# A change to a kernel

A Trainium2 kernel in raw Bass for eight cores. Each change is traced through the code before it is run; then its result is given, and at the end why.

## The inputs

From the reference program:

~~~python
D_MODEL = 1024
BATCH = 2
SEQ = 8192
DEPTH = 1
CHUNK = 64
N_LEFT_CHUNKS = 8
BAND = (N_LEFT_CHUNKS + 1) * CHUNK
MIX_WIDTH = D_MODEL
CONV_WIDTH = MIX_WIDTH // 2
ATTN_WIDTH = MIX_WIDTH - CONV_WIDTH
HEAD_DIM = 64
N_HEADS = ATTN_WIDTH // HEAD_DIM
CONV_KERNEL = 31
MAX_REL = 128
D_FF = 2816
FFN_CONV_KERNEL = 3
IN_COLS = 2 * CONV_WIDTH + 3 * ATTN_WIDTH
EPS = 1e-6
NEG_INF = -1e30
kernel_name = "chunk_causal_conformer_hybrid_block"
def setup_inputs(seed: int = 0) -> dict:
    key = jax.random.key(seed)
    ks = jax.random.split(key, 20)
    L = DEPTH
    nrm = jax.random.normal
    f32 = jnp.float32
    return {
        "x": nrm(ks[0], (BATCH, SEQ, D_MODEL), f32),
        "norm_mix_pre": 1.0 + 0.05 * nrm(ks[1], (L, D_MODEL), f32),
        "w_in": nrm(ks[2], (L, D_MODEL, IN_COLS), f32) * D_MODEL ** -0.5,
        "conv_dw_w": nrm(ks[3], (L, CONV_KERNEL, CONV_WIDTH), f32) * CONV_KERNEL ** -0.5,
        "conv_dw_b": 0.01 * nrm(ks[4], (L, CONV_WIDTH), f32),
        "conv_ln_g": 1.0 + 0.05 * nrm(ks[5], (L, CONV_WIDTH), f32),
        "conv_ln_b": 0.01 * nrm(ks[6], (L, CONV_WIDTH), f32),
        "rel_bias": 0.5 * nrm(ks[7], (L, N_HEADS, 2 * MAX_REL + 1), f32),
        "w_out": nrm(ks[8], (L, MIX_WIDTH, D_MODEL), f32) * MIX_WIDTH ** -0.5,
        "norm_mix_post": 1.0 + 0.05 * nrm(ks[9], (L, D_MODEL), f32),
        "norm_ffn_pre": 1.0 + 0.05 * nrm(ks[10], (L, D_MODEL), f32),
        "w_up": nrm(ks[11], (L, D_MODEL, 2 * D_FF), f32) * D_MODEL ** -0.5,
        "ffn_dw_w": nrm(ks[12], (L, FFN_CONV_KERNEL, 2 * D_FF), f32) * FFN_CONV_KERNEL ** -0.5,
        "ffn_dw_b": 0.01 * nrm(ks[13], (L, 2 * D_FF), f32),
        "w_down": nrm(ks[14], (L, D_FF, D_MODEL), f32) * D_FF ** -0.5,
        "norm_ffn_post": 1.0 + 0.05 * nrm(ks[15], (L, D_MODEL), f32),
    }
~~~

## The kernel

This version passes the check below. Parts that the changes do not touch are left out, as marked.

~~~python
import numpy as np
from contextlib import ExitStack
import concourse.bass as bass
import concourse.mybir as mybir
from concourse.bass_utils import run_bass_kernel_spmd
F32 = mybir.dt.float32
BF16 = mybir.dt.bfloat16
AF = mybir.ActivationFunctionType
ALU = mybir.AluOpType
D = 1024
NT = 21
NQ = 17
QC = NQ * 128
OWN = 2048
DFF = 2816
NH = 130
EPS = 1e-6
DEBUG = False
class Sched:
    def __init__(self, nc, es):
        self.nc = nc
        self.es = es
        self.eng = {"pe": nc.tensor, "act": nc.scalar, "dve": nc.vector,
                    "pool": nc.gpsimd, "sp": nc.sync}
        self.sem = {e: es.enter_context(nc.semaphore("s_" + e)) for e in self.eng}
        self.cnt = {e: 0 for e in self.eng}
        self.known = {e: {} for e in self.eng}
        self.res = {}
        self.dsem = {}
        self.ninst = {e: 0 for e in self.eng}
    def _need(self, e, tok, out):
        if tok is None:
            return
        sem, name, val, peng = tok
        if peng == "pe" and e == "pe":
            return
        if self.known[e].get(name, 0) >= val:
            return
        cur = out.get(name)
        if cur is None or cur[2] < val:
            out[name] = tok
    def _emit_waits(self, e, need):
        for name, tok in need.items():
            self.eng[e].wait_ge(tok[0], tok[2])
            self.known[e][name] = tok[2]
    def _deps(self, e, reads, writes):
        need = {}
        for r in reads:
            st = self.res.get(r)
            if st is not None:
                self._need(e, st["w"], need)
        for w in writes:
            st = self.res.get(w)
            if st is not None:
                self._need(e, st["w"], need)
                for t in st["r"].values():
                    self._need(e, t, need)
        self._emit_waits(e, need)
    def _record(self, tok, reads, writes):
        for r in reads:
            st = self.res.setdefault(r, {"w": None, "r": {}})
            cur = st["r"].get(tok[1])
            if cur is None or cur[2] < tok[2]:
                st["r"][tok[1]] = tok
        for w in writes:
            self.res[w] = {"w": tok, "r": {}}
    def op(self, e, fn, reads=(), writes=()):
        self._deps(e, reads, writes)
        ins = fn()
        self.cnt[e] += 1
        ins.then_inc(self.sem[e], 1)
        tok = (self.sem[e], "s_" + e, self.cnt[e], e)
        self._record(tok, reads, writes)
        self.ninst[e] += 1
        return tok
    def mm(self, fn, reads=(), writes=(), last=True):
        e = "pe"
        self._deps(e, reads, writes)
        ins = fn()
        self.ninst[e] += 1
        if last:
            self.cnt[e] += 1
            ins.then_inc(self.sem[e], 1)
            tok = (self.sem[e], "s_pe", self.cnt[e], e)
        else:
            tok = (self.sem[e], "s_pe", self.cnt[e] + 1, e)
        self._record(tok, reads, writes)
        return tok
    def dma(self, q, slot, fn, reads=(), writes=()):
        if slot not in self.dsem:
            self.dsem[slot] = [self.es.enter_context(self.nc.semaphore("d_" + slot)), 0]
# ... lines 92 to 101 left out
        return tok
    def fence(self, engines=("pe", "act", "dve", "pool", "sp")):
        toks = []
        for f in self.eng:
            if self.cnt[f] > 0:
                toks.append((self.sem[f], "s_" + f, self.cnt[f], f))
        for slot, ds in self.dsem.items():
            if ds[1] > 0:
                toks.append((ds[0], "d_" + slot, ds[1], None))
        for e in engines:
            need = {}
            for t in toks:
                if t[3] == e:
                    continue
                self._need(e, t, need)
            self._emit_waits(e, need)
def build_program():
    nc = bass.Bass("TRN2", target_bir_lowering=False)
    dr = lambda name, shape, dt=F32, kind="ExternalInput": nc.dram_tensor(name, shape, dt, kind=kind).ap()
# ... lines 121 to 134 left out
    h1s = nc.dram_tensor("h1s", [OWN, D], F32).ap()
    scr1 = nc.dram_tensor("scr1", [4, 16, 128, NH], BF16).ap()
    scr2 = nc.dram_tensor("scr2", [4, 16, 128, NH - 1], F32).ap()
    dbg = {}
    with ExitStack() as es:
        S = Sched(nc, es)
        big = es.enter_context(nc.sbuf_tensor("big", [128, 51200], F32))
        def view(off, shape, dt):
            n = int(np.prod(shape))
            esz = 4 if dt == F32 else 2
            nb = n * esz
            assert off % 4 == 0 and nb % 4 == 0 and off + nb <= 204800, (off, nb)
            ap = big[:, off // 4:(off + nb) // 4]
            if dt != F32:
                ap = ap.bitcast(dt)
            if len(shape) == 2:
                ap = ap.rearrange("p (a b) -> p a b", a=shape[0])
            elif len(shape) == 3:
                ap = ap.rearrange("p (a b c) -> p a b c", a=shape[0], b=shape[1])
            return ap
        def dump(name, ap, shape, dt, reads):
            if not DEBUG:
                return
            t = nc.dram_tensor("dbg_" + name, [128] + list(shape), dt, kind="ExternalOutput").ap()
            dbg[name] = t
            S.dma("sp", "dbg_" + name, lambda: nc.sync.dma_start(out=t, in_=ap), reads=reads)
# ... lines 161 to 172 left out
        def newstat(n=1):
            i = stat_i[0]
            stat_i[0] += n
            assert stat_i[0] <= 448
            return i
# ... lines 178 to 189 left out
        R_U = 20480
        R_CAT = 53312
        R_KQV = 88128
        R_HG = 148880
        R_T = 166528
        u2T = view(R_U, [8, 2052], BF16)
        conv_outT = view(R_CAT, [4, QC], BF16)
        attn_outT = view(R_CAT + 17408, [4, QC], BF16)
        kT = view(R_KQV, [4, NT * 128], BF16)
        qT = view(R_KQV + 21504, [4, QC], BF16)
# ... lines 200 to 202 left out
        mexp = view(11264, [8, 16], BF16)
        def rstd_from(ssq_col, out_col, n_feat, reads):
            tmp = newstat()
            S.op("pool", lambda: nc.gpsimd.tensor_scalar(out=stat[:, tmp:tmp + 1], in0=stat[:, ssq_col:ssq_col + 1],
                                                        scalar1=1.0 / n_feat, scalar2=EPS, op0=ALU.mult, op1=ALU.add),
                 reads=reads, writes=[("st", tmp)])
            S.op("pool", lambda: nc.gpsimd.tensor_tensor(out=stat[:, out_col:out_col + 1], in0=stat[:, tmp:tmp + 1],
                                                        in1=nh1, op=ALU.pow),
                 reads=[("st", tmp), "nh"], writes=[("st", out_col)])
        def rstd_act(ssq_col, out_col, n_feat, reads):
            tmp = newstat()
            S.op("act", lambda: nc.scalar.activation(out=stat[:, tmp:tmp + 1], in_=stat[:, ssq_col:ssq_col + 1], func=AF.Ln,
                                                     scale=1.0 / n_feat, bias=EPS),
                 reads=reads, writes=[("st", tmp)])
            S.op("act", lambda: nc.scalar.activation(out=stat[:, out_col:out_col + 1], in_=stat[:, tmp:tmp + 1], func=AF.Exp,
                                                     scale=-0.5),
                 reads=[("st", tmp)], writes=[("st", out_col)])
        with ExitStack() as psA:
            PP = [psA.enter_context(nc.psum_tensor("pp%d" % i, [128, 2, 512], F32)) for i in range(3)]
            pf = [PP[i // 2][:, i % 2, :] for i in range(6)]
            ptb2 = psA.enter_context(nc.psum_tensor("ptb2", [128, 2, 1024], BF16))
            ptb = [ptb2[:, i, :] for i in range(2)]
            pfi = [0]
            def nbank():
                i = pfi[0] % 6
                pfi[0] += 1
                return i
# ... lines 230 to 233 left out
            junk = view(R_T + 28672, [1024], BF16)
            S.op("pool", lambda: nc.gpsimd.memset(nh1, -0.5), writes=["nh"])
            w_in_v = w_in_d.rearrange("(k p) c -> p k c", p=128)
            for k in range(8):
                S.dma("pool", "w_in%d" % k, lambda k=k: nc.gpsimd.dma_start(out=W_in[:, k, 1536:2560], in_=w_in_v[:, k, 1536:2560]),
                      writes=[("W_in", k, 0)])
            def a1_late_setup():
                for k in range(8):
                    S.dma("pool", "w_inb%d" % k, lambda k=k: nc.gpsimd.dma_start(out=W_in[:, k, 0:1536], in_=w_in_v[:, k, 0:1536]),
                          writes=[("W_in", k, 1)])
                S.dma("pool", "c_wsh", lambda: nc.gpsimd.dma_start(out=wsh, in_=wsh_d.rearrange("p (a b) -> p a b", b=16)), writes=["wsh"])
                S.dma("pool", "c_mexp", lambda: nc.gpsimd.dma_start(out=mexp, in_=mexp_d.rearrange("p (a b) -> p a b", b=16)), writes=["mexp"])
                S.op("pool", lambda: nc.gpsimd.memset(V1[:, :, :, 64:65], 1.0), writes=["V1ones"])
                S.op("pool", lambda: nc.gpsimd.tensor_scalar(out=V1[:, 0:5, :, 64:65], in0=V1[:, 0:5, :, 64:65],
                                                            scalar1=flag[:, 0:1], scalar2=1e-30, op0=ALU.mult, op1=ALU.max),
                     reads=["flag", "V1ones"], writes=["V1ones"])
# ... lines 250 to 255 left out
            def a1_dma(ti):
                gi, j, w, lastj = tile_info[ti]
                if w < 4:
                    return
                xt = xt_ring[w % 4]
                S.dma("sp", "xt%d" % (w % 4), lambda: nc.sync.dma_start(out=xt, in_=xw[w * 128:(w + 1) * 128, :]),
                      writes=[("xt", w % 4)])
            def a1_s1a(ti):
                gi, j, w, lastj = tile_info[ti]
                xt = xt_ring[w % 4]; xk = ("xt", w % 4)
                ub = ub_ring[w % 4]; ubk = ("ub", w % 4)
                c_ssq, c_r = newstat(), newstat()
                S.op("act", lambda: nc.scalar.activation(out=junk, in_=xt, func=AF.Square, accum_out=stat[:, c_ssq:c_ssq + 1]),
                     reads=[xk], writes=["junk", ("st", c_ssq)])
                rstd_from(c_ssq, c_r, D, [("st", c_ssq)])
                S.op("dve", lambda: nc.vector.scalar_tensor_tensor(out=ub, in0=xt, scalar=stat[:, c_r:c_r + 1], in1=gb[0],
                                                                   op0=ALU.mult, op1=ALU.mult),
                     reads=[xk, ("st", c_r), ("gb", 0)], writes=[ubk])
            def a1_s1b(ti):
                gi, j, w, lastj = tile_info[ti]
                ub = ub_ring[w % 4]; ubk = ("ub", w % 4)
                pt = ptb[w % 2]; ptk = ("ptb", w % 2)
                for k in range(8):
                    S.mm(lambda k=k: nc.tensor.transpose(out=pt[:, k * 128:(k + 1) * 128], in_=ub[:, k * 128:(k + 1) * 128],
                                                         identity=ident_b),
                         reads=[ubk, "ident_b"], writes=[ptk], last=(k == 7))
            def a1_s2(ti):
                gi, j, w, lastj = tile_info[ti]
                ut = uT_ring[gi % 3]
                pt = ptb[w % 2]; ptk = ("ptb", w % 2)
                S.op("act", lambda: nc.scalar.copy(out=ut[:, :, j * 128:(j + 1) * 128],
                                                   in_=pt[:, :].rearrange("p (k t) -> p k t", k=8)),
                     reads=[ptk], writes=[("uT", gi % 3)])
            def a1_proj(gi, hooks):
                t0, nt, full = groups[gi]
                N = nt * 128
# ... lines 292 to 295 left out
                def maybe_hook():
                    nblk[0] += 1
                    if hooks and nblk[0] > 2:
                        hooks.pop(0)()
                def proj_block(col0, lo=0):
                    maybe_hook()
                    b = nbank()
                    for k in range(8):
                        S.mm(lambda k=k: nc.tensor.matmul(pf[b][:, :N - lo], lhsT=W_in[:, k, col0:col0 + 128],
                                                          rhs=ut[:, k, lo:N], start=(k == 0), stop=(k == 7)),
                             reads=[("W_in", k, 0 if col0 >= 1536 else 1), utk], writes=[("pf", b)], last=(k == 7))
                    return b
                if full:
                    lo = 96 if nt == 1 else 0
                    M = N - lo
                    n0 = (ct0 + lo - 96) // 16
# ... lines 312 to 333 left out
                for j in range(nt):
# ... lines 335 to 342 left out
                    if evac_flip[0] % 2 == 0:
                        S.op("act", lambda: nc.scalar.copy(out=V1[:, w, :, 0:64], in_=src), reads=[("pf", b)], writes=[("V1", w)])
                    else:
                        S.op("dve", lambda: nc.vector.tensor_copy(out=V1[:, w, :, 0:64], in_=src), reads=[("pf", b)], writes=[("V1", w)])
                    evac_flip[0] += 1
# ... lines 348 to 382 left out
            T = view(R_U, [192, 8, 16], BF16)
            hin = view(R_U + 49152, [64, NH], BF16)
            cf = view(R_T, [64, NH - 1], F32)
            E = view(R_HG, [8, 640], BF16)
# ... lines 387 to 393 left out
            def build_E(h):
                et = etmp[h % 4]; ek = ("etmp", h % 4)
                S.dma("sp", "et%d" % (h % 4), lambda: nc.sync.dma_start(out=et, in_=biasT_d[h]), reads=[("scr1", c) for c in range(4)],
                      writes=[ek])
                S.op("act", lambda: nc.scalar.activation(out=E[:, h, :], in_=et, func=AF.Exp), reads=[ek] + [("scr1", c) for c in range(4)],
                     writes=[("E", h)])
            def build_T(q):
                S.op("dve", lambda: nc.vector.tensor_tensor(
                    out=T[:, q * 24:(q + 1) * 24, :, :],
                    in0=wsh[:, q * 24:(q + 1) * 24, :].unsqueeze(2).to_broadcast([128, 24, 8, 16]),
                    in1=mexp.unsqueeze(1).to_broadcast([128, 24, 8, 16]), op=ALU.mult),
                     reads=["wsh", "mexp"], writes=[("T", q)])
            for q in range(8):
                build_T(q)
            for h in range(8):
                build_E(h)
            for u in range(22):
                blocks = [b_ for b_ in range(3 * u, min(3 * u + 3, 64))]
                nb = len(blocks)
                b = nbank()
                ps = pf[b][:, 0:3 * (NH - 1)].rearrange("p (j n) -> p j n", j=3)
                for j, blk in enumerate(blocks):
                    for m in range(3):
                        S.mm(lambda j=j, blk=blk, m=m, ps=ps: nc.tensor.matmul(
                            ps[:, j, (m // 2):NH - 1], lhsT=T[:, blk * 3 + m, :, :].rearrange("p c r -> p (c r)"),
                            rhs=hin[:, blk, (1 if m == 0 else 0):(NH if m == 0 else NH - 1 - m // 2)],
                            start=(m == 0), stop=(m == 2), skip_group_check=True),
                             reads=[("T", (blk * 3 + m) // 24), ("hin", blk // 16)], writes=[("pf", b)],
                             last=(m == 2 and j == nb - 1))
                if u % 2 == 0:
                    S.op("act", lambda ps=ps, u=u, nb=nb: nc.scalar.copy(out=cf[:, 3 * u:3 * u + nb, :], in_=ps[:, 0:nb, :]),
                         reads=[("pf", b)], writes=[("cfu", u)])
                else:
                    S.op("dve", lambda ps=ps, u=u, nb=nb: nc.vector.tensor_copy(out=cf[:, 3 * u:3 * u + nb, :], in_=ps[:, 0:nb, :]),
                         reads=[("pf", b)], writes=[("cfu", u)])
                for cc in range(4):
                    if (16 * cc + 15) // 3 == u:
                        for c8 in range(8):
                            S.dma("sp", "cfs%d" % cc, lambda cc=cc, c8=c8: nc.sync.dma_start(
                                out=scr2[cc][:, c8 * 16:(c8 + 1) * 16, :].rearrange("r p n -> r (p n)"),
                                in_=cf[c8 * 16:(c8 + 1) * 16, cc * 16:(cc + 1) * 16, :].rearrange("p b n -> p (b n)")),
                                  reads=[("cfu", u_) for u_ in range(16 * cc // 3, u + 1)], writes=[("scr2", cc, c8)])
            conv_done = [("T", q) for q in range(8)] + [("hin", c) for c in range(4)]
            st_done = [("cfu", u_) for u_ in range(22)]
            cfa = [view(20224 + c * 16 * (NH - 1) * 4, [16, NH - 1], F32) for c in range(4)]
            assert o <= 20224 and 20224 + 64 * (NH - 1) * 4 <= R_CAT
            for c in range(4):
                S.dma("sp", "cfl%d" % c, lambda c=c: nc.sync.dma_start(out=cfa[c], in_=scr2[c].rearrange("r p n -> p r n")),
                      reads=[("scr2", c, c8) for c8 in range(8)],
                      writes=[("cfa", c)] + [("cfn", g, c) for g in range(1, 6)] + conv_done)
            cb = view(R_T, [4, 512], BF16)
            csq = view(R_T + 4096, [4, 512], BF16)
            mean_of = [view(R_T + 8192 + i * 2048, [512], F32) for i in range(2)]
            var_of = [view(R_T + 12288 + i * 2048, [512], F32) for i in range(2)]
            def ln_parts(gi):
                t0, nt, full = groups[gi]
                halo = nt == 1
                R, NN = (2, 1) if halo else (16, 32)
                N = R * NN
                r0 = 14 if halo else 0
                n0 = 0 if halo else 1 + 32 * (gi - 2)
                b1, b2 = 4, 5
                cfn = [cfa[c][:, r0:r0 + R, n0:n0 + NN] for c in range(4)]
                rn = lambda ap: ap[:, :N].rearrange("p (r n) -> p r n", r=R)
                mean = mean_of[gi % 2]; mk = ("mean", gi % 2)
                var = rstdv = var_of[gi % 2]; vk = ("var", gi % 2)
                ck = lambda c: ("cfn", gi, c)
                parts = []
                def prep(c):
                    S.op("dve", lambda: nc.vector.tensor_scalar(out=cfn[c], in0=cfn[c], scalar1=cvec[:, c, 0:1],
                                                                scalar2=None, op0=ALU.add),
                         reads=[ck(c), "cvec"], writes=[ck(c)])
                    S.op("dve", lambda: nc.vector.tensor_copy(out=rn(cb[:, c, :]), in_=cfn[c]), reads=[ck(c)], writes=[("cb", c)] + st_done)
                    S.op("pool", lambda: nc.gpsimd.tensor_tensor(out=rn(csq[:, c, :]), in0=cfn[c], in1=cfn[c], op=ALU.mult),
                         reads=[ck(c)], writes=[("csq", c)] + st_done)
                for c in range(4):
                    parts.append(lambda c=c: prep(c))
                parts.append(lambda: None)
                def stats():
# ... lines 473 to 475 left out
                    for c in range(4):
                        S.mm(lambda c=c: nc.tensor.matmul(pf[b2][:, :N], lhsT=ones_b, rhs=csq[:, c, :N], start=(c == 0), stop=(c == 3)),
                             reads=["ones_b", ("csq", c)], writes=[("pf", b2)], last=(c == 3))
                    S.op("act", lambda: nc.scalar.mul(out=mean[:, :N], in_=pf[b1][:, :N], mul=1.0 / 512), reads=[("pf", b1)], writes=[mk] + st_done)
                    S.op("dve", lambda: nc.vector.tensor_tensor(out=var[:, :N], in0=mean[:, :N], in1=mean[:, :N], op=ALU.mult),
                         reads=[mk], writes=[vk] + st_done)
                    S.op("dve", lambda: nc.vector.scalar_tensor_tensor(out=var[:, :N], in0=pf[b2][:, :N], scalar=1.0 / 512, in1=var[:, :N],
                                                                       op0=ALU.mult, op1=ALU.subtract),
                         reads=[("pf", b2), vk], writes=[vk])
                    S.op("dve", lambda: nc.vector.tensor_scalar(out=var[:, :N], in0=var[:, :N], scalar1=0.0, scalar2=EPS, op0=ALU.max, op1=ALU.add),
                         reads=[vk], writes=[vk])
                parts.append(stats)
                def rstd():
                    S.op("act", lambda: nc.scalar.activation(out=var[:, :N], in_=var[:, :N], func=AF.Ln), reads=[vk], writes=[vk])
                    S.op("act", lambda: nc.scalar.activation(out=rstdv[:, :N], in_=var[:, :N], func=AF.Exp, scale=-0.5),
                         reads=[vk], writes=[vk])
                parts.append(rstd)
                def znorm(c):
                    S.op("pool", lambda: nc.gpsimd.tensor_tensor(out=cfn[c], in0=cfn[c], in1=rn(mean), op=ALU.subtract),
                         reads=[ck(c), mk], writes=[ck(c)])
                    S.op("dve", lambda: nc.vector.tensor_tensor(out=cfn[c], in0=cfn[c], in1=rn(rstdv), op=ALU.mult),
                         reads=[ck(c), vk], writes=[ck(c)])
                for c in range(4):
                    parts.append(lambda c=c: znorm(c))
                def silu():
                    for c in range(4):
                        o0 = 126 if halo else 128 + 512 * (gi - 2)
                        dst = conv_outT[:, c, o0:o0 + N].rearrange("p (n r) -> p r n", r=R)
                        src = cfn[c]
                        S.op("act", lambda c=c, dst=dst, src=src: nc.scalar.activation(
                            out=dst, in_=src, func=AF.Silu, scale=cvec[:, c, 1:2], bias=cvec[:, c, 2:3]),
                             reads=[ck(c), "cvec", ("coT", 4, "pad")] + conv_done, writes=[("coT", c, gi)])
                silus.append(silu)
                return parts
            S.op("pool", lambda: nc.gpsimd.memset(conv_outT[:, :, 0:126], 0.0), writes=[("coT", 4, "pad")] + conv_done)
            ln_hooks, silus = [], []
            for gi in range(1, 6):
                ln_hooks += ln_parts(gi)
            pT_ring = [view(5120 + i * 2048, [2, 512], BF16) for i in range(3)]
            attn_tok = view(11264, [4, 512], BF16)
            rden = view(15360, [8], F32)
            W_out = view(R_T + 20480, [8, 1024], BF16)
            w_out_v = w_out_d.rearrange("(k p) c -> p k c", p=128)
            a2_keys = st_done + [("etmp", 2), ("etmp", 3)]
            wout_loaded = [False]
            def load_wout():
                if wout_loaded[0]:
                    return
                wout_loaded[0] = True
                for k in range(8):
                    S.dma("pool", "w_out%d" % k, lambda k=k: nc.gpsimd.dma_start(out=W_out[:, k, :], in_=w_out_v[:, k, :]),
                          writes=[("W_out", k)] + a2_keys)
            obank = [ptb[i][:, :].bitcast(F32) for i in range(2)]
            LA = 2
            QL = 32
            S.op("pool", lambda: nc.gpsimd.memset(attn_outT[:, :, 0:128 - QL], 0.0), writes=[("aoT", 4, "pad")] + conv_done)
            old_consts = ["wsh", "mexp"]
            for gi, (n0, nt, full) in enumerate(groups):
                if not full:
                    continue
                if n0 == 4 and nt == 1:
                    kts = [4, 3, 2, 1, 0]
                    for hp in range(4):
                        si = hp
                        pp = PP[si % 2]
                        ppk = [("pf", 2 * (si % 2)), ("pf", 2 * (si % 2) + 1)]
                        pT = pT_ring[si % 3]; pk = ("pT", si % 3)
                        for hh in range(2):
                            p0 = hh * 64
                            for j, kt in enumerate(kts):
                                S.mm(lambda hh=hh, p0=p0, j=j, kt=kt: nc.tensor.matmul(
                                    pp[:, hh, j * QL:(j + 1) * QL], lhsT=kT[p0:p0 + 64, hp, kt * 128:(kt + 1) * 128],
                                    rhs=qT[p0:p0 + 64, hp, 128 - QL:128], start=(j == 0), stop=(j == 4), skip_group_check=True),
                                     reads=[("kT", hp, g) for g in range(6)] + [("qT", hp, g) for g in range(1, 6)],
                                     writes=ppk, last=(hh == 1 and j == 4))
                        S.op("act", lambda: nc.scalar.activation(out=pT[:, :, 0:5 * QL], in_=pp[:, :, 0:5 * QL], func=AF.Exp),
                             reads=ppk, writes=[pk] + old_consts)
                        ev = E[:, 2 * hp:2 * hp + 2, :].rearrange("p h (j x) -> p h j x", x=128)[:, :, :, 128 - QL:128]
                        S.op("dve", lambda: nc.vector.tensor_tensor(
                            out=pT[:, :, 0:5 * QL].rearrange("p h (j x) -> p h j x", x=QL),
                            in0=pT[:, :, 0:5 * QL].rearrange("p h (j x) -> p h j x", x=QL), in1=ev, op=ALU.mult),
                             reads=[pk, ("E", 2 * hp), ("E", 2 * hp + 1)], writes=[pk])
                        for hh in range(2):
                            h = 2 * hp + hh
                            for j, kt in enumerate(kts):
                                S.mm(lambda hh=hh, h=h, j=j, kt=kt: nc.tensor.matmul(
                                    obank[hh][0:QL, 0:65], lhsT=pT[:, hh, j * QL:(j + 1) * QL], rhs=V1[:, kt, h, :],
                                    start=(j == 0), stop=(j == 4), skip_group_check=True),
                                     reads=[pk, ("V1", kt), "V1ones"], writes=[("ptb", hh)], last=(j == 4))
                            rd = rden[0:QL, hh * 4:hh * 4 + 1]
                            rk = ("rden", hh)
                            S.op("dve", lambda hh=hh, rd=rd: nc.vector.reciprocal(out=rd, in_=obank[hh][0:QL, 64:65]),
                                 reads=[("ptb", hh)], writes=[rk])
                            S.op("dve", lambda hh=hh, rd=rd, h=h: nc.vector.tensor_tensor(
                                out=attn_tok[0:QL, 0, h * 64:(h + 1) * 64], in0=obank[hh][0:QL, 0:64],
                                in1=rd.to_broadcast([QL, 64]), op=ALU.mult),
                                 reads=[("ptb", hh), rk], writes=[("atok", h)] + old_consts)
                    pt = ptb[0]; ptk = ("ptb", 0)
                    for c in range(4):
                        S.mm(lambda c=c: nc.tensor.transpose(out=pt[:, c * QL:(c + 1) * QL], in_=attn_tok[0:QL, 0, c * 128:(c + 1) * 128],
                                                             identity=ident_b[0:QL, 0:QL]),
                             reads=[("atok", h_) for h_ in range(8)] + ["ident_b"], writes=[ptk], last=(c == 3))
                    S.op("act", lambda: nc.scalar.copy(out=attn_outT[:, :, 128 - QL:128],
                                                       in_=pt[:, 0:4 * QL].rearrange("p (c t) -> p c t", c=4)),
                         reads=[ptk, ("aoT", 4, "pad")], writes=[("aoT", 4)])
                    continue
                n1 = n0 + nt - 1
# ... lines 583 to 609 left out
                    if si + LA < len(steps):
                        emit_score(si + LA)
                    S.op("dve", lambda: nc.vector.tensor_tensor(out=pT[:, :, :Nq], in0=pT[:, :, :Nq],
                                                                in1=E[:, 2 * hp:2 * hp + 2, (a - kt) * 128:(bq - kt + 1) * 128], op=ALU.mult),
                         reads=[pk, ("E", 2 * hp), ("E", 2 * hp + 1)], writes=[pk])
                    for hh in range(2):
                        h = 2 * hp + hh
                        for n in range(a, bq + 1):
                            first = (kt == n0 - 4 and n == a)
                            lastmm = (kt == n1 and n == bq)
                            S.mm(lambda n=n, first=first, lastmm=lastmm, hh=hh, h=h: nc.tensor.matmul(
                                obank[hh][:, (n - n0) * 65:(n - n0) * 65 + 65], lhsT=pT[:, hh, (n - a) * 128:(n - a + 1) * 128],
                                rhs=V1[:, kt, h, :], start=first, stop=lastmm, skip_group_check=True),
                                 reads=[pk, ("V1", kt), "V1ones"], writes=[("ptb", hh)], last=(n == bq))
                    if kt == n1:
                        ov2 = ptb2[:, :, :].bitcast(F32)[:, :, 0:nt * 65].rearrange("p h (n d) -> p h n d", n=nt)
                        rd2 = rden[:, 0:8].rearrange("p (h n) -> p h n", h=2)[:, :, 0:nt]
                        S.op("dve", lambda: nc.vector.reciprocal(out=rd2.unsqueeze(3), in_=ov2[:, :, :, 64:65]),
                             reads=[("ptb", 0), ("ptb", 1)], writes=["rden2"])
                        S.op("dve", lambda: nc.vector.tensor_tensor(
                            out=attn_tok[:, 0:nt, 2 * hp * 64:(2 * hp + 2) * 64].rearrange("p n (h d) -> p h n d", h=2),
                            in0=ov2[:, :, :, 0:64], in1=rd2.unsqueeze(3).to_broadcast([128, 2, nt, 64]), op=ALU.mult),
                             reads=[("ptb", 0), ("ptb", 1), "rden2"], writes=[("atok", 2 * hp), ("atok", 2 * hp + 1)])
                for n in range(n0, n1 + 1):
                    pt = ptb[n % 2]; ptk = ("ptb", n % 2)
                    for c in range(4):
                        S.mm(lambda c=c, n=n, pt=pt: nc.tensor.transpose(out=pt[:, c * 128:(c + 1) * 128],
                                                                         in_=attn_tok[:, n - n0, c * 128:(c + 1) * 128], identity=ident_b),
                             reads=[("atok", h_) for h_ in range(8)] + ["ident_b"], writes=[ptk], last=(c == 3))
                    S.op("dve", lambda n=n, pt=pt: nc.vector.tensor_copy(out=attn_outT[:, :, (n - 4) * 128:(n - 3) * 128],
                                                                         in_=pt[:, 0:512].rearrange("p (c t) -> p c t", c=4)),
                         reads=[ptk], writes=[("aoT", n)])
            while ln_hooks:
                ln_hooks.pop(0)()
            for f in silus:
                f()
            dump("aoT", attn_outT, [4, QC], BF16, [("aoT", n) for n in range(4, NT)])
            S.fence()
            for i in range(1, 4):
                S.dma("act", "c_g%d" % i, lambda i=i: nc.scalar.dma_start(out=gb[i], in_=gvec_d[i:i + 1, :].partition_broadcast(128)),
                      writes=[("gb", i)])
            xt_ring = [view(R_KQV + 16384 + i * 4096, [1024], F32) for i in range(3)]
            h1_ring = [view(R_KQV + 28672 + i * 4096, [1024], F32) for i in range(4)]
            ub_ring = [view(R_KQV + 45056 + i * 2048, [1024], BF16) for i in range(2)]
            junk = view(R_KQV + 49152, [1024], BF16)
            S.op("pool", lambda: nc.gpsimd.memset(u2T[:, :, 2050:2052], 0.0), writes=["u2T_pad"])
            O_WD = R_CAT
            O_ACT = O_WD + 45056
            O_WR = O_ACT + 45232
            NRING = 8
            PF = 6
            wring = [view(O_WR + i * 2048, [8, 128], BF16) for i in range(NRING)]
            w_up_v = w_up_d.rearrange("(k p) c -> p k c", p=128)
            seq = []
            for H in range(2):
                for j in range(22):
                    seq.append((H, j, 0))
                    seq.append((H, j, 1))
            def load_wup(si):
                H, j, isval = seq[si]
                cbk = (22 + j) if isval else j
                slot = si % NRING
                S.dma("pool", "wup%d" % slot, lambda: nc.gpsimd.dma_start(out=wring[slot], in_=w_up_v[:, :, cbk * 128:(cbk + 1) * 128]),
                      writes=[("wring", slot)])
            for si in range(PF):
                load_wup(si)
            def a4_s0(i):
                w = i + 4
                xt = xt_ring[i % 3]
                S.dma("sp", "xt4%d" % (i % 3), lambda: nc.sync.dma_start(out=xt, in_=xw[w * 128:(w + 1) * 128, :]),
                      writes=[("xt4", i % 3)])
                pp = PP[i % 3]
                for half in range(2):
                    for k in range(8):
                        src = conv_outT if k < 4 else attn_outT
                        S.mm(lambda k=k, half=half, src=src: nc.tensor.matmul(
                            pp[:, half, :], lhsT=src[:, k % 4, i * 128:(i + 1) * 128],
                            rhs=W_out[:, k, half * 512:(half + 1) * 512], start=(k == 0), stop=(k == 7)),
                             reads=[("W_out", k)] + ([("coT", k, g) for g in range(1, 6)] if k < 4 else [("aoT", w), ("aoT", 4, "pad")]),
                             writes=[("pf", 2 * (i % 3) + half)], last=(k == 7))
            def a4_s1(i):
                pp = PP[i % 3]
                xt = xt_ring[i % 3]; xk = ("xt4", i % 3)
                h1 = h1_ring[i % 4]; hk = ("h1", i % 4)
                c_sum, c_r = newstat(), newstat()
                S.op("act", lambda: nc.scalar.activation(out=junk.rearrange("p (a b) -> p a b", a=2), in_=pp[:, :, :], func=AF.Square,
                                                         accum_out=stat[:, c_sum:c_sum + 1]),
                     reads=[("pf", 2 * (i % 3)), ("pf", 2 * (i % 3) + 1)], writes=["junk4", ("st", c_sum)])
                rstd_act(c_sum, c_r, D, [("st", c_sum)])
                for half in range(2):
                    S.op("dve", lambda half=half: nc.vector.scalar_tensor_tensor(
                        out=h1[:, half * 512:(half + 1) * 512], in0=pp[:, half, :], scalar=stat[:, c_r:c_r + 1],
                        in1=gb[1][:, half * 512:(half + 1) * 512], op0=ALU.mult, op1=ALU.mult),
                         reads=[("pf", 2 * (i % 3) + half), ("st", c_r), ("gb", 1)], writes=[hk])
                S.op("dve", lambda: nc.vector.tensor_tensor(out=h1, in0=h1, in1=xt, op=ALU.add),
                     reads=[hk, xk], writes=[hk])
            def a4_s2(i):
                h1 = h1_ring[i % 4]; hk = ("h1", i % 4)
                ub = ub_ring[i % 2]; ubk = ("ub4", i % 2)
                if i >= 1:
                    S.dma("sp", "h1w%d" % (i % 4), lambda: nc.sync.dma_start(out=h1s[(i - 1) * 128:i * 128, :], in_=h1),
                          reads=[hk], writes=[("h1s", i - 1)])
                c2, c2r = newstat(), newstat()
                S.op("act", lambda: nc.scalar.activation(out=junk, in_=h1, func=AF.Square, accum_out=stat[:, c2:c2 + 1]),
                     reads=[hk], writes=["junk4", ("st", c2)])
                rstd_act(c2, c2r, D, [("st", c2)])
                S.op("dve", lambda: nc.vector.scalar_tensor_tensor(out=ub, in0=h1, scalar=stat[:, c2r:c2r + 1], in1=gb[2],
                                                                   op0=ALU.mult, op1=ALU.mult),
                     reads=[hk, ("st", c2r), ("gb", 2)], writes=[ubk])
            def a4_s2b(i):
                ub = ub_ring[i % 2]; ubk = ("ub4", i % 2)
                pt = ptb[i % 2]; ptk = ("ptb", i % 2)
                for k in range(8):
                    S.mm(lambda k=k: nc.tensor.transpose(out=pt[:, k * 128:(k + 1) * 128], in_=ub[:, k * 128:(k + 1) * 128],
                                                         identity=ident_b),
                         reads=[ubk, "ident_b"], writes=[ptk], last=(k == 7))
            def a4_s3(i):
                pt = ptb[i % 2]; ptk = ("ptb", i % 2)
                ptv = pt[:, :].rearrange("p (k t) -> p k t", k=8)
                if i >= 1:
                    S.op("act", lambda: nc.scalar.copy(out=u2T[:, :, 2 + (i - 1) * 128:2 + i * 128], in_=ptv),
                         reads=[ptk], writes=[("u2T", i)])
                else:
                    S.op("act", lambda: nc.scalar.activation(out=u2T[:, :, 0:2], in_=ptv[:, :, 126:128], func=AF.Identity,
                                                             scale=flag[:, 0:1]),
                         reads=[ptk, "flag"], writes=[("u2T", 0)])
            for t in range(NQ + 5):
                if 0 <= t - 5 < NQ:
                    a4_s3(t - 5)
                if 0 <= t - 4 < NQ:
                    a4_s2b(t - 4)
                if 0 <= t - 3 < NQ:
                    a4_s2(t - 3)
                if 0 <= t - 1 < NQ:
                    a4_s1(t - 1)
                if t < NQ:
                    a4_s0(t)
            dump("u2T", u2T, [8, 2052], BF16, [("u2T", i) for i in range(NQ)] + ["u2T_pad"])
            S.fence()
        with ExitStack() as psB:
            PU = [psB.enter_context(nc.psum_tensor("pu%d" % i, [128, 3, 512], F32)) for i in range(2)]
            PD = psB.enter_context(nc.psum_tensor("pd", [128, 1024], F32))
            o = R_CAT
            W_down = view(o, [22, 1024], BF16); o += 45056
            act = view(o, [22, 1028], BF16); o += 45232
            assert o == O_WR
            o += NRING * 2048
            tA = [view(o + i * 4104, [3, 342], F32) for i in range(3)]; o += 3 * 4104
            tB = [view(o, [3, 342], F32)]; o += 4104
            h1r = [view(o + i * 4096, [1024], F32) for i in range(2)]; o += 8192
            ot = [view(o + i * 4096, [1024], F32) for i in range(2)]; o += 8192
            junk = view(o, [1024], BF16); o += 2048
            xsb = [view(o + i * 4128, [3, 344], F32) for i in range(2)]; o += 2 * 4128
            assert o <= 204800, o
            w_down_v = w_down_d.rearrange("(f p) c -> p f c", p=128)
            def emit_wdown(H):
                b0 = 1024 * H
                for i in range(8):
                    tile = H * 8 + i
                    if i % 2 == 0:
                        pdv, pdk = PD[:, :], "PD"
                    else:
                        pdv, pdk = PU[1][:, 0:2, :].rearrange("p a b -> p (a b)"), ("PU", 1)
                    for half in range(2):
# ... lines 774 to 779 left out
                    S.dma("sp", "h1r%d" % (tile % 2), lambda tile=tile, hr=hr: nc.sync.dma_start(out=hr, in_=h1s[tile * 128:(tile + 1) * 128, :]),
                          reads=[("h1s", tile)], writes=[hrk])
                    c_s, c_r = newstat(), newstat()
                    S.op("act", lambda c_s=c_s: nc.scalar.activation(out=junk, in_=pdv, func=AF.Square, accum_out=stat[:, c_s:c_s + 1]),
                         reads=[pdk], writes=["junkB", ("st", c_s)])
                    rstd_from(c_s, c_r, D, [("st", c_s)])
                    oo = ot[tile % 2]; ok = ("ot", tile % 2)
                    S.op("dve", lambda oo=oo, c_r=c_r: nc.vector.scalar_tensor_tensor(out=oo, in0=pdv, scalar=stat[:, c_r:c_r + 1], in1=gb[3],
                                                                                     op0=ALU.mult, op1=ALU.mult),
                         reads=[pdk, ("st", c_r), ("gb", 3)], writes=[ok])
                    S.op("dve", lambda oo=oo, hr=hr: nc.vector.tensor_tensor(out=oo, in0=oo, in1=hr, op=ALU.add),
                         reads=[ok, hrk], writes=[ok])
# ... lines 792 to 794 left out
            for si, (H, j, isval) in enumerate(seq):
                if si + PF < len(seq):
                    load_wup(si + PF)
                if si < 22:
                    S.dma("pool", "w_down%d" % si, lambda f=si: nc.gpsimd.dma_start(out=W_down[:, f, :], in_=w_down_v[:, f, :]),
                          writes=[("W_down", si)])
                b0 = 1024 * H
                cbk = (22 + j) if isval else j
                slot = si % NRING
                pu = PU[si % 2]; puk = ("PU", si % 2)
                for k in range(8):
                    for v in range(3):
                        S.mm(lambda k=k, v=v, pu=pu: nc.tensor.matmul(pu[:, v, 0:344], lhsT=wring[slot][:, k, :],
                                                                      rhs=u2T[:, k, b0 + 342 * v:b0 + 342 * v + 344],
                                                                      start=(k == 0), stop=(k == 7)),
                             reads=[("wring", slot)] + [("u2T", i_) for i_ in range(NQ)] + ["u2T_pad"],
                             writes=[puk], last=(k == 7 and v == 2))
                ta = tA[si % 3]; tak = ("tA", si % 3)
# ... lines 813 to 827 left out
                if not isval:
                    def tail(av=av, ta=ta, tak=tak, j=j):
                        S.op("act", lambda: nc.scalar.activation(out=av, in_=ta, func=AF.Gelu_apprx_tanh),
                             reads=[tak], writes=[("act", j)])
                else:
                    def tail(av=av, ta=ta, tak=tak, j=j):
                        S.op("dve", lambda: nc.vector.tensor_tensor(out=av, in0=av, in1=ta, op=ALU.mult),
                             reads=[tak, ("act", j)], writes=[("act", j)])
# ... lines 836 to 845 left out
_CACHE = {}
# ... lines 847 to 878 left out
def kernel(**inputs):
# ... lines 880 to 882 left out
    for c in range(8):
# ... lines 884 to 889 left out
        m["xw"] = xwin
        m["flag"] = np.full((128, 1), 1.0 if s > 0 else 0.0, np.float32)
        in_maps.append(m)
    if "nc" not in _CACHE:
# ... lines 894 to 903 left out
~~~

## The check

Each version is built for the chip and then run in the instruction-level simulator with its race detector on. The run must end, and the outputs must be finite and agree with the reference within bounds. A version can fail by a data race, a semaphore race, a deadlock, NaN or inf, wrong values, a read of memory that it has not written, or a refusal by the build. The simulator fills memory that was never written with NaN and refuses most reads of bytes that still belong to an earlier tile.

## Change 1, to the kernel above

~~~diff
--- before.py
+++ after.py
@@ -435,6 +435,9 @@
                                   reads=[("cfu", u_) for u_ in range(16 * cc // 3, u + 1)], writes=[("scr2", cc, c8)])
             conv_done = [("T", q) for q in range(8)] + [("hin", c) for c in range(4)]
             st_done = [("cfu", u_) for u_ in range(22)]
+            QL = 32
+            S.op("pool", lambda: nc.gpsimd.memset(conv_outT[:, :, 0:126], 0.0), writes=[("coT", 4, "pad")] + conv_done)
+            S.op("pool", lambda: nc.gpsimd.memset(attn_outT[:, :, 0:128 - QL], 0.0), writes=[("aoT", 4, "pad")] + conv_done)
             cfa = [view(20224 + c * 16 * (NH - 1) * 4, [16, NH - 1], F32) for c in range(4)]
             assert o <= 20224 and 20224 + 64 * (NH - 1) * 4 <= R_CAT
             for c in range(4):
@@ -507,7 +510,6 @@
                              reads=[ck(c), "cvec", ("coT", 4, "pad")] + conv_done, writes=[("coT", c, gi)])
                 silus.append(silu)
                 return parts
-            S.op("pool", lambda: nc.gpsimd.memset(conv_outT[:, :, 0:126], 0.0), writes=[("coT", 4, "pad")] + conv_done)
             ln_hooks, silus = [], []
             for gi in range(1, 6):
                 ln_hooks += ln_parts(gi)
@@ -527,8 +529,6 @@
                           writes=[("W_out", k)] + a2_keys)
             obank = [ptb[i][:, :].bitcast(F32) for i in range(2)]
             LA = 2
-            QL = 32
-            S.op("pool", lambda: nc.gpsimd.memset(attn_outT[:, :, 0:128 - QL], 0.0), writes=[("aoT", 4, "pad")] + conv_done)
             old_consts = ["wsh", "mexp"]
             for gi, (n0, nt, full) in enumerate(groups):
                 if not full:
@@ -641,7 +641,7 @@
                          reads=[ptk], writes=[("aoT", n)])
             while ln_hooks:
                 ln_hooks.pop(0)()
-            for f in silus:
+            for f in silus[:2]:
                 f()
             dump("aoT", attn_outT, [4, QC], BF16, [("aoT", n) for n in range(4, NT)])
             S.fence()
@@ -652,7 +652,10 @@
             h1_ring = [view(R_KQV + 28672 + i * 4096, [1024], F32) for i in range(4)]
             ub_ring = [view(R_KQV + 45056 + i * 2048, [1024], BF16) for i in range(2)]
             junk = view(R_KQV + 49152, [1024], BF16)
-            S.op("pool", lambda: nc.gpsimd.memset(u2T[:, :, 2050:2052], 0.0), writes=["u2T_pad"])
+            for f in silus[2:]:
+                f()
+            S.op("pool", lambda: nc.gpsimd.memset(u2T[:, :, 2050:2052], 0.0), reads=[("coT", c, g) for c in range(4) for g in range(1, 6)],
+                 writes=["u2T_pad"])
             O_WD = R_CAT
             O_ACT = O_WD + 45056
             O_WR = O_ACT + 45232
@@ -685,7 +688,7 @@
                         S.mm(lambda k=k, half=half, src=src: nc.tensor.matmul(
                             pp[:, half, :], lhsT=src[:, k % 4, i * 128:(i + 1) * 128],
                             rhs=W_out[:, k, half * 512:(half + 1) * 512], start=(k == 0), stop=(k == 7)),
-                             reads=[("W_out", k)] + ([("coT", k, g) for g in range(1, 6)] if k < 4 else [("aoT", w), ("aoT", 4, "pad")]),
+                             reads=[("W_out", k)] + ([("coT", k, 1 if i == 0 else 2 + (i - 1) // 4)] if k < 4 else [("aoT", w), ("aoT", 4, "pad")]),
                              writes=[("pf", 2 * (i % 3) + half)], last=(k == 7))
             def a4_s1(i):
                 pp = PP[i % 3]
@@ -695,7 +698,7 @@
                 S.op("act", lambda: nc.scalar.activation(out=junk.rearrange("p (a b) -> p a b", a=2), in_=pp[:, :, :], func=AF.Square,
                                                          accum_out=stat[:, c_sum:c_sum + 1]),
                      reads=[("pf", 2 * (i % 3)), ("pf", 2 * (i % 3) + 1)], writes=["junk4", ("st", c_sum)])
-                rstd_act(c_sum, c_r, D, [("st", c_sum)])
+                rstd_from(c_sum, c_r, D, [("st", c_sum)])
                 for half in range(2):
                     S.op("dve", lambda half=half: nc.vector.scalar_tensor_tensor(
                         out=h1[:, half * 512:(half + 1) * 512], in0=pp[:, half, :], scalar=stat[:, c_r:c_r + 1],
@@ -712,7 +715,7 @@
                 c2, c2r = newstat(), newstat()
                 S.op("act", lambda: nc.scalar.activation(out=junk, in_=h1, func=AF.Square, accum_out=stat[:, c2:c2 + 1]),
                      reads=[hk], writes=["junk4", ("st", c2)])
-                rstd_act(c2, c2r, D, [("st", c2)])
+                rstd_from(c2, c2r, D, [("st", c2)])
                 S.op("dve", lambda: nc.vector.scalar_tensor_tensor(out=ub, in0=h1, scalar=stat[:, c2r:c2r + 1], in1=gb[2],
                                                                    op0=ALU.mult, op1=ALU.mult),
                      reads=[hk, ("st", c2r), ("gb", 2)], writes=[ubk])
~~~

### Trace

1. Hunks in order.
 - `QL = 32` and two pool memsets (`conv_outT[:, :, 0:126]`, `attn_outT[:, :, 0:96]`) move ahead of the four `cfl` DMAs. Keys touched: both pads and `conv_done`.
 - The same memsets and `QL` leave their old places.
 - Only `silus[:2]` runs before the fence. `silus[2:]` runs after it, following the `gb` DMAs.
 - The `u2T` pad memset gains reads on all twenty `("coT", c, g)` keys.
 - `a4_s0` reads one coT key per k instead of five.
 - `a4_s1` and `a4_s2` use `rstd_from` (Pool) instead of `rstd_act` (ACT).

2. Do the earlier memsets hit live bytes? T is at 20480 with 192*8*16*2 = 49152 bytes, so it ends at 69632. hin has 64*130*2 = 16640 bytes and ends at 86272. conv_outT is 53312 to 70720; its memset slices start at 53312, 57664, 62016 and 66368 and are 252 bytes each, all inside T. attn_outT starts at 70720; its slices of 192 bytes start at 70720, 75072, 79424 and 83776, all inside hin. Each memset has `writes=[...] + conv_done`, which names all T and hin keys, so `_deps` waits for their writers and for the conv matmuls that read them. The last conv matmul of u = 21 increments s_pe. The bytes are free at that point.

3. Do the `cfl` DMAs still wait for T's readers? `_record` replaces each conv_done entry with the second memset's pool token and clears the readers. `cfl0` writes conv_done, so it waits for that pool value, and the memset itself waited for PE. The order is transitive. cfa spans 20224 to 20224 + 33024 = 53248, below R_CAT 53312, so a load cannot overwrite the zeroed pads. `cfl` also reads its scr2 keys as before. The inner lines of `dma` are left out, but its arguments have not changed here.

4. What did the old position give the silus? A silu reads `("coT", 4, "pad")` and conv_done. conv_done now ends with the `cfl3` token instead of the attn memset token; the pad key carries the conv memset. The silu's data comes through `ck(c)`, last written by DVE in `znorm`. For the attention output, the halo copy reads `("aoT", 4, "pad")`. The ordinary copies to columns from 128 on wait for PE transposes, which sit in PE order behind the conv matmuls that read hin. Nothing relied on the old position, and `QL` is defined before its first use.

5. Which silus move? `silus.append(silu)` runs once per `ln_parts(gi)` with gi = 1..5, so `[:2]` is gi 1 (halo) and gi 2, and `[2:]` is gi 3, 4, 5. All ln_hooks are drained before either slice, so every `znorm` is emitted before the fence. The closures hold their own cfn, N, R, gi; `cvec` is a shared view. Its offset and that of `gb` are in left-out lines, so an overlap with the `gb` loads cannot be judged from print.

6. What do post-fence buffers overlay while silus 3 to 5 still read cfa? xt_ring starts at 104512, h1_ring at 116800, ub_ring at 133184, junk at 137280 and ends at 139328. wring is 143600 to 159984. None touches cfa or conv_outT. u2T is 20480 + 8*2052*2 = 53312, so it covers nearly all of cfa. Two writers need checking: the pad memset and `a4_s3`.

7. Pad memset: it writes columns 2050:2052 of every k, over cfa bytes for k = 0 to 6. Its reads contain every `("coT", c, g)`, whose writers are the silu ACT tokens. The largest is c = 3, gi = 5, and s_act reaches that value only after all twelve late silus have incremented. The added reads close this one.

8. `a4_s3(i)`: its keys are ptb and u2T only, with none on cfn. Could the ACT copy start while a silu still reads cfa? First trip, i = 0 at t = 5: the copy waits for the PE transposes. Those wait for ub on DVE, which waits for `("st", c2r)` from Pool. Pool's tensor_scalar waits for the ACT Square that wrote `("st", c2)`. That Square is emitted after the silus and its s_act value is higher, so the wait covers every silu completion. The path is silus, s_act, Pool, DVE, PE, ACT. At i = 8 and i = 16 the same chain exists with larger values. It holds through semaphores, not just queue order.

9. Does each `a4_s0` read what it needs? gi 2 writes 128 to 640, gi 3 to 1152, gi 4 to 1664, gi 5 to 2176. Tile i reads i*128 to i*128+128. i = 1 and i = 4 give key 2 (128 to 640); i = 5 and 8 give 3; i = 9 and 12 give 4; i = 13 and 16 give 5, ending at 2176. i = 0 reads 0:128: pad 0:126 from the memset and 126:128 from gi 1, both before the fence. The mapping is exact. Later silus write other columns than tiles being read. W_out occupies 187008 to 203392, and the silus do not write there.

10. Is `rstd_from` legal and complete here? The operands are stat columns and nh1 in SBUF, never PSUM, as the Trainium skill demands of GpSimd. The first op writes `("st", tmp)`; the second reads it, and `_need` skips same-engine waits only for PE, so Pool waits on itself. The DVE consumer reads `("st", c_r)`, now a Pool token. Both helpers take one extra stat column, so the 448 limit sees the same count. nh1 is set by the `"nh"` memset, and `emit_wdown` still uses it later, so its bytes are kept through this phase. The value is (mean + EPS)^-0.5, the same as Exp(-0.5 Ln).

11. Can it deadlock? Pool's order is pad memset, six wup DMAs, then the rstd pairs. The memset waits for ACT silus, which wait only on pre-fence work already known. Each rstd waits for a Square emitted before it. Every wait points to an instruction earlier in emission order, and PE groups end with `last=(k == 7)`. No cycle forms.

12. PSUM: late silus touch no bank. The Squares and DVE reads on PP keep their keys. ACT reads PP before Pool and DVE follow, as `("st", c_r)` still orders the DVE read behind the Square.

13. Weighing: no fault follows from the printed lines. The riskiest access is the `a4_s3` write of u2T over cfa read by late silus, closed by the Square that `rstd_from(c2, c2r, D, [("st", c2)])` waits for. Next is the pad memset, closed by its new reads. The residue is the unseen offset of cvec against gb. The forecast is that the version passes.

Verdict before the run: it passes the check (chance of passing: 93 in 100).

### Result

The version passed the check.

## Why change 1 passed

A near version failed with a data race:

~~~text
RaceCondition: Single-core race (core 0)
READ(big) without proper synchronization with prior op WRITE(big) which is Pool instruction #118, but this READ is only synchronized with Pool instructions through #117.
Prior Instruction I-4876 :  PL Memset out=[dt.bfloat16@big_set+12290:[[102400, 128], [2052, 8], [1, 2]]] mode=Const constant=0  update:S[s_pool]++1
Current Instruction I-4933 : ACT Activation out=[dt.bfloat16@big_set+27296:[[102400, 128], [1, 16], [16, 32]]] in=[dt.float32@big_set+5089:[[51200, 128], [129, 16], [1, 32]], dt.float32@big_set+4354:[[51200, 128], [1, 1]], dt.float32@big_set+4353:[[51200, 128], [1, 1]], 0] func=ActivationFunctionType.Silu  update:S[s_act]++1
~~~

From that version to this one:

~~~diff
--- before.py
+++ after.py
@@ -653,5 +653,8 @@
             ub_ring = [view(R_KQV + 45056 + i * 2048, [1024], BF16) for i in range(2)]
             junk = view(R_KQV + 49152, [1024], BF16)
-            S.op("pool", lambda: nc.gpsimd.memset(u2T[:, :, 2050:2052], 0.0), writes=["u2T_pad"])
+            for f in silus[2:]:
+                f()
+            S.op("pool", lambda: nc.gpsimd.memset(u2T[:, :, 2050:2052], 0.0), reads=[("coT", c, g) for c in range(4) for g in range(1, 6)],
+                 writes=["u2T_pad"])
             O_WD = R_CAT
             O_ACT = O_WD + 45056
@@ -735,6 +738,4 @@
                          reads=[ptk, "flag"], writes=[("u2T", 0)])
             for t in range(NQ + 5):
-                if t in (2, 6, 10):
-                    silus[2 + t // 4]()
                 if 0 <= t - 5 < NQ:
                     a4_s3(t - 5)
~~~

The riskiest place is u2T (bytes 20480 to 53312) over cfa (20224 to 53248): the late silus read cfa under `("cfn", gi, c)`, while u2T writers use other keys, so `_deps` sees no overlap by itself. The code's rule decides: an order between engines exists only where a shared key, a chain of such keys or a fence makes a wait.

The pad memset is held by `reads=[("coT", c, g) for c in range(4) for g in range(1, 6)]`: Pool waits for the last silu's s_act value.

The near version lacks those reads and emits `silus[2 + t // 4]()` at t = 2, 6, 10, after the memset. Its message names this pair. Memset start 12290 is 10240 + 2050, the pad of k = 0. Silu start 5089 is 5056 + 33, so c = 0, gi = 3. The pad is float word 6145, and 6145 - 5089 = 8 * 129 + 24: row 8, column 24 of 32, a true overlap. ACT knew Pool only through #117, the memset being #118.

`a4_s3` is held by the Square → Pool → DVE → PE → ACT chain, since all silus now precede that Square. In the near version `silus[4]` at t = 10 follows `a4_s3` of i = 1 to 4, which likely overwrites its cfa input too (not run).

On a chip. No chip run of this version is shown, and a pass in the simulator leaves that open.

The trace in hindsight. Steps 6 to 8 decided it: u2T over cfa, then the added reads for the pad memset and the semaphore chain for `a4_s3`. One small statement is inexact: step 8 says that the keys of `a4_s3` are ptb and u2T only, but the i = 0 branch also reads `"flag"`, which changes nothing in the ordering. The recounts agree: 53248 against 53312, wring 143600 to 159984, twelve late silus, tile 16 ending at 2176. Step 5 left the offset of cvec against gb open, a matter of left-out lines. The message puts two cvec operands at float words 4353 and 4354, below cfa; gb stays unprinted, and the pass settles that doubt for the simulator only. Step 10's "its bytes are kept" also rests on an unprinted offset of nh1; the pass supports it, again in the simulator. Step 3 leaned on `dma`, whose body is partly left out.

To carry over. When late readers of a buffer are moved past a fence, list every write to a view over the same bytes under another key, and find for each a named read or a semaphore chain that makes it wait for the last of those readers.
